# A change to a kernel

A Trainium2 kernel in raw Bass. Each change is traced through the code before it is run; then its result is given, and at the end why.

## The inputs

From the reference program:

~~~python
D_MODEL = 1024
BATCH = 1
SEQ = 2048
DEPTH = 2
DEC_BATCH = 8
DEC_SEQ = 4
PAST_LEN = 2048
PAGE_SIZE = 128
N_AB = (DEPTH + 1) // 2
N_C = DEPTH // 2
EPS = 1e-6
NEG_INF = -1e30
CHUNK = 64
A_HEADS = 8
A_KV_HEADS = 2
A_HEAD_DIM = 64
A_ROPE_DIM = A_HEAD_DIM // 4
ROPE_THETA = 500000.0
IDX_HEADS = 4
IDX_DIM = 64
IDX_ROPE_DIM = IDX_DIM // 4
TOPK_MAX = 256
Q_BLOCK = 128
A_WIDTH = A_HEADS * A_HEAD_DIM
A_KV_WIDTH = A_KV_HEADS * A_HEAD_DIM
IDX_Q_WIDTH = IDX_HEADS * IDX_DIM
B_HEADS = 4
B_QK_DIM = 64
B_V_DIM = 128
B_QK_WIDTH = B_HEADS * B_QK_DIM
B_WIDTH = B_HEADS * B_V_DIM
RET_THETA = 10000.0
C_QK_HEADS = 4
C_V_HEADS = 8
C_QK_DIM = 128
C_V_DIM = 128
C_QK_WIDTH = C_QK_HEADS * C_QK_DIM
C_WIDTH = C_V_HEADS * C_V_DIM
CONV_W = 4
C_CONV_DIM = 2 * C_QK_WIDTH + C_WIDTH
AB_SIZES = (A_WIDTH, A_KV_WIDTH, A_KV_WIDTH, IDX_Q_WIDTH, IDX_DIM, IDX_HEADS, A_WIDTH,
            B_QK_WIDTH, B_QK_WIDTH, B_WIDTH, B_WIDTH)
AB_IN = sum(AB_SIZES)
C_IN = sum(C_SIZES)
def setup_inputs(seed: int = 0) -> dict:
    key = jax.random.key(seed)
    ks = iter(jax.random.split(key, 24))
    def nrm(shape, scale):
        return scale * jax.random.normal(next(ks), shape, F32)
    n_pages = PAST_LEN // PAGE_SIZE
    n_pool = (DEC_BATCH * n_pages * 5) // 4
    page_table = jax.random.permutation(next(ks), n_pool)[:DEC_BATCH * n_pages]
    page_table = page_table.reshape(DEC_BATCH, n_pages).astype(jnp.int32)
    a_log = jnp.log(jax.random.uniform(next(ks), (N_C, C_V_HEADS), F32, 1.0, 16.0))
    dt = jnp.exp(jax.random.uniform(next(ks), (N_C, C_V_HEADS), F32, math.log(1e-3), math.log(1e-1)))
    dt_bias = dt + jnp.log(-jnp.expm1(-dt))
    return {
        'x_prompt': nrm((BATCH, SEQ, D_MODEL), 1.0),
        'x_sample': nrm((DEC_BATCH, DEC_SEQ, D_MODEL), 1.0),
        'cache_k': nrm((N_AB, n_pool, PAGE_SIZE, A_KV_HEADS, A_HEAD_DIM), 1.0),
        'cache_v': nrm((N_AB, n_pool, PAGE_SIZE, A_KV_HEADS, A_HEAD_DIM), 1.0),
        'cache_kidx': nrm((N_AB, n_pool, PAGE_SIZE, IDX_DIM), 1.0),
        'state_ret': nrm((N_AB, DEC_BATCH, B_HEADS, B_QK_DIM, B_V_DIM), 0.3),
        'state_gdn': nrm((N_C, DEC_BATCH, C_V_HEADS, C_QK_DIM, C_V_DIM), 0.1),
        'state_conv': nrm((N_C, DEC_BATCH, CONV_W - 1, C_CONV_DIM), 1.0),
        'page_table': page_table,
        'norm_w': 1.0 + nrm((DEPTH, D_MODEL), 0.02),
        'w_in_ab': nrm((N_AB, D_MODEL, AB_IN), D_MODEL ** -0.5),
        'w_out_ab': nrm((N_AB, AB_OUT, D_MODEL), AB_OUT ** -0.5),
        'gn_ret': 1.0 + nrm((N_AB, B_WIDTH), 0.02),
        'w_in_c': nrm((N_C, D_MODEL, C_IN), D_MODEL ** -0.5),
        'conv_w': nrm((N_C, CONV_W, C_CONV_DIM), CONV_W ** -0.5),
        'a_log': a_log,
        'dt_bias': dt_bias,
        'gdn_norm': 1.0 + nrm((N_C, C_V_DIM), 0.02),
        'w_out_c': nrm((N_C, C_WIDTH, D_MODEL), C_WIDTH ** -0.5),
        'final_norm': 1.0 + nrm((D_MODEL,), 0.02),
    }
def setup_inputs(seed=0):
    import zlib
    import numpy as np
    out = dict(_drawn_inputs(seed))
    spreads = {}
    factors = {'gn_ret': 5.357,
     'gdn_norm': 21.254,
     'final_norm': 8.0,
     'cache_k': 3.282,
     'cache_kidx': 2.733}
    for name, (base, spread) in spreads.items():
        noise = np.random.default_rng([zlib.crc32(name.encode()), seed]).standard_normal(out[name].shape)
        drawn = base * np.exp(spread * noise) if base else spread * noise
        out[name] = __import__('jax').numpy.asarray(drawn.astype(out[name].dtype))
    for name, factor in factors.items():
        out[name] = (out[name] * factor).astype(out[name].dtype)
    return out
~~~

## The kernel

This version passes the check below. Parts that the changes do not touch are left out, as marked.

~~~python
import concourse.bass as bass
from concourse import mybir
from contextlib import ExitStack
import numpy as np
FP = mybir.dt.float32
BF = mybir.dt.bfloat16
I32 = mybir.dt.int32
ALU = mybir.AluOpType
ACT = mybir.ActivationFunctionType
AX = mybir.AxisListType.X
ds = bass.ds
P = 128
D = 1024
KD = D // P
SEQ, DB, DT = 2048, 8, 4
NT = SEQ // P
# ... lines 17 to 36 left out
GROUPS = 4
GT = NT // GROUPS
CH = 512
# ... lines 40 to 42 left out
CC, CIN = 2048, 3088
# ... lines 44 to 84 left out
def after(n):
    return n + START
def link_in(eng, sem):
    n = [0]
    def link(ins=None):
# ... lines 90 to 102 left out
        return pe.matmul(out, src, ident, start=True, stop=True)
# ... lines 104 to 111 left out
        hT = sb("hT", [P, 3, KD, P])
        junk = sb("squares", [P, D])
        pr = sb("pr_out", [P, 2, AW])
        ident = sb("ident0", [P, P])
        nw0 = sb("nw0", [P, KD])
        ssum, rstd, nhalf = sb("ssum0", [P, 2]), sb("rstd0", [P, 2]), sb("nhalf0", [P, 1])
        ptab = sb("ptab0", [1, DB * NPG], I32)
        npool = io["cache_k"].shape[0]
        PT = [ctx.enter_context(nc.psum_tensor("P0T%d" % k, [P, 512], FP)) for k in range(2)]
        PA = [ctx.enter_context(nc.psum_tensor("P0A%d" % k, [P, 512], FP)) for k in range(6)]
# ... lines 122 to 267 left out
                    key_pages(pool, *eighths[t])
# ... lines 269 to 274 stand in the diff
    steps = []
    def add(place, engine, name, *which):
        steps.append((place, engine, name, which))
    for n in range(-4, NT):
# ... lines 279 to 339 left out
        if t >= 0:
# ... lines 341 to 359 left out
# ... lines 360 to 365 stand in the diff
# ... lines 366 to 369 left out
def sample_steps(add):
# ... lines 371 to 389 left out
# ... lines 390 to 395 stand in the diff
    else:
        add(place, "act", "signs", s, k)
        add(place + 1.6, "act", "side", s, k)
        add(place + 3.2, "act", "move", s, k)
def layer0_mixers(nc, io, S):
    ctx = ExitStack()
    with ctx:
        def sb(name, shape, dt=FP):
            return ctx.enter_context(nc.sbuf_tensor(name, shape, dt))
        pra, prb = sb("pra", [P, AW]), sb("prb", [P, ABW - AW])
        hT, wb = sb("hT_ahead", [P, KD, P]), sb("wb", [P, 4, 2, CH])
        kT, ikT = sb("kT", [P, SEQ]), sb("ikT", [P, SEQ])
        vst = sb("vst", [P, NT, P])
        isc = sb("isc", [P, 3, SKEYS])
# ... lines 410 to 413 left out
        ident, cmask = sb("ident", [P, P]), sb("cmask_t", [P, P])
# ... lines 415 to 434 left out
# ... lines 435 to 440 stand in the diff
# ... lines 441 to 451 left out
        def ps(name):
            return ctx.enter_context(nc.psum_tensor(name, [P, 512], FP))
        PX = [ps("PX0"), ps("PX1")]
        PS = [ps("PS0"), ps("PS1")]
        PB = ps("PB")
        PT = [ps("PT0"), ps("PT1")]
        PO = ps("PO")
# ... lines 459 to 463 left out
        COLS = {t: widths(t) for t in range(NT)}
        LAST = {t: len(COLS[t]) - 1 for t in range(NT)}
        PAIRS = [(t, r) for t in range(NT) for r in range(4)]
        def nth(name, *which):
            return after(NTH[(name,) + which])
# ... lines 469 to 481 left out
        def _(pe):
# ... lines 483 to 642 left out
            def turn_o(t):
                pe.wait_ge(S["o_copied"], nth("copy_o", t))
# ... lines 645 to 650 stand in the diff
# ... lines 651 to 664 left out
                elif name == "project":
                    project(*which)
                elif name == "turn_p":
# ... lines 668 to 673 stand in the diff
# ... lines 674 to 681 left out
        def _(act):
# ... lines 683 to 743 left out
            def exponents(t, r):
                act.wait_ge(S["max_ready"], nth("maxima", t, r))
                for a in range(2):
                    row, col = sm[:, 2 * (r % 2) + a, 0:(t + 1) * P], 2 * r + a
                    act.activation(row, row, ACT.Exp, bias=negm[:, t % 2, col:col + 1], scale=HD ** -0.5,
                                   accum_out=rsum[:, t % 2, col:col + 1]).then_inc(S["exp_done"], 1)
# ... lines 750 to 763 left out
            def s_rectify(c):
                w = s_width(c)
                act.wait_ge(S["s_index_ps"], after(c + 1))
                if c >= 2:
                    act.wait_ge(S["s_weight_ps"], after(c - 1))
                act.activation(relu[:, c % 2, 0:w], PS[0][:, 0:w], ACT.Relu, scale=1.0 / 16).then_inc(S["s_relu_done"], 1)
            def copy_o(t):
                act.wait_ge(S["v_done"], nth("times_v", t, 3, LAST[t]))
# ... lines 772 to 777 stand in the diff
# ... lines 778 to 794 left out
                elif name == "keep_b":
                    keep_b(*which)
                elif name == "exp":
# ... lines 798 to 803 stand in the diff
# ... lines 804 to 807 left out
        def _(dve):
            link, fresh = link_in(dve, S["dve_link"])
            def weigh(f, c, j):
                u, w = unit("weigh", f, c, j), COLS[f][c]
                dst = isc[:, f % 3, c * CH:c * CH + w]
# ... lines 813 to 881 left out
                dve.scalar_tensor_tensor(tie, order, need, tie, ALU.is_le, ALU.mult).then_inc(S["ranked"], 1)
# ... lines 883 to 949 left out
                dve.tensor_copy(s_row[:, c * CH:c * CH + w], PS[1][0:SR, 0:w]).then_inc(S["s_scored"], 1)
# ... lines 951 to 1004 left out
            def gn_square(f):
# ... lines 1006 to 1011 stand in the diff
# ... lines 1012 to 1044 left out
                elif name == "s_count":
# ... lines 1046 to 1051 stand in the diff
        def _(pool):
# ... lines 1053 to 1142 left out
                pool.tensor_scalar(s_wsel, s_rep, s_wcol, None, ALU.mult).then_inc(S["s_selected"], 1)
# ... lines 1144 to 1171 left out
        def _(sp):
# ... lines 1173 to 1238 left out
            def store_yb(f):
                sp.wait_ge(S["gn_gated"], nth("gn_gate", f))
                sp.dma_start(io["yab_all"][f * P:(f + 1) * P, 512:1024], yb[:, :]).then_inc(S["yb_stored"], 16)
# ... lines 1242 to 1247 stand in the diff
                elif name == "load_h":
# ... lines 1249 to 1259 left out
                elif name == "s_load":
# ... lines 1261 to 1266 stand in the diff
                    store_ya(*which)
            sp.wait_ge(S["kv_stored"], after(48 * NT))
            sp.wait_ge(S["sample_stored"], after(16))
            sp.wait_ge(S["s_mask_stored"], after(16 * 4 * HB))
# ... lines 1271 to 1276 stand in the diff
    c0_loaded hT_sb hT_stored0 hT_stored1 hT_stored2 idx_kept m_evac m_ps n0_ready pr_stored0 pr_stored1
    ptab0_loaded rstd0_ready ss0_ready value_kept w0_loaded0 w0_loaded1 w0_loaded2 x0_loaded0 x0_loaded1 x0_loaded2 x0_scaled xT_ps"""
LAYER0_SIGNALS = """
    a_gated a_loaded a_out b_copied b_kept b_turned bounded c_loaded causal_ready counted exp_done
    gates_ready gn_centred gn_gated gn_squared gn_summed h_loaded index_ps inverted iw_kept k_copied k_turned
    kdecayed kv_stored mask_ready masked max_ready moved o_copied o_turned over_counted over_ready p_copied p_turned projected
    q_copied q_turned qdecayed ranked relu_done ret_copied ret_masked ret_out_ps ret_state_ps ret_stored
# ... lines 1284 to 1290 stand in the diff
    tanh4 v4_0 v4_1 vm4 vt4 ya4 yab4 yb4 z4_loaded zeroed4 zeroed5"""
# ... lines 1292 to 1298 stand in the diff
    s_raw_ready s_rawT_ps s_cvh_ready s_cvt_ready s_cv_ready s_crow_ps s_crow_ready s_stored"""
# ... lines 1300 to 1304 left out
AHEAD_SIGNALS = """
# ... lines 1306 to 1317 left out
def layer0_samples(nc, io, S):
    ctx = ExitStack()
    with ctx:
        def sb(name, shape, dt=FP):
            return ctx.enter_context(nc.sbuf_tensor(name, shape, dt))
        def ps(name):
            return ctx.enter_context(nc.psum_tensor(name, [P, 512], FP))
# ... lines 1325 to 1340 left out
        ident = sb("ident4", [P, P])
# ... lines 1342 to 1362 left out
        PA = [ps("SA0"), ps("SA1")]
        PS = [ps("SS0"), ps("SS1")]
        PT = [ps("ST0"), ps("ST1")]
# ... lines 1366 to 1713 left out
def layer0_out_and_conv(nc, io, S, ab_all, ident, arena):
    ctx = ExitStack()
    with ctx:
        def sb(name, shape, dt=FP):
            return ctx.enter_context(nc.sbuf_tensor(name, shape, dt))
        def ps(name):
            return ctx.enter_context(nc.psum_tensor(name, [P, 512], FP))
        w_c = sb("w_c", [P, KD, CC])
        w_o = arena[:, W_O:W_CZ].rearrange("p (c d) -> p c d", c=KD)
        w_z = arena[:, W_CZ:Y_T].rearrange("p (c d) -> p c d", c=KD)
        hT = sb("hT2", [P, KD, GT * P])
        rows4 = sb("rows4", [P, 4, D])
        yab, hn, xin, y1 = [rows4[:, i, :] for i in range(4)]
# ... lines 1727 to 1732 left out
        cw = sb("cw", [P, CONV, NBLK])
        nw1 = sb("nw1", [P, KD])
        gn = sb("gn_t", [P, P])
        zg = sb("zg", [P, 512])
        nhalf = sb("nhalf2", [P, 1])
        stat = sb("stat2", [P, 2])
        ssum, rstd = stat[:, 0:1], stat[:, 1:2]
        rep = sb("rep2", [P, SR])
# ... lines 1741 to 1744 left out
        crw = spare[0:3 + DB * 3, :]
# ... lines 1746 to 1749 left out
        kept_rows = space[0:3 + DB * 3, 0:CC]
# ... lines 1751 to 1756 stand in the diff
        PB = [ps("QB0"), ps("QB1")]
# ... lines 1758 to 1761 left out
        cqk, sq, Cc, T, Xs, xtmp, Y = [m[n] for n in ("cqk", "sq", "Cc", "T", "Xs", "xtmp", "Y")]
# ... lines 1763 to 1779 left out
# ... lines 1780 to 1818 stand in the diff
# ... lines 1819 to 1854 left out
            def sample_in():
                sp.wait_ge(S["pre_ready"], after(1))
                for q in range(4):
                    sp.dma_start(s_yab[fold(q), :], io["yab_all"][NEW, 256 * q:256 * q + 256]).then_inc(S["s_yab_loaded"], 16)
                for q in range(4):
                    sp.dma_start(s_xin[fold(q), :], io["x_all"][NEW, 256 * q:256 * q + 256]).then_inc(S["s_x_loaded"], 16)
            def pad_rows():
                empty = io["x_all"][SEQ + SR:ROWS, :]
                for dst in (io["y1_all"][SEQ + SR:ROWS, :], io["zg_all"][SEQ + SR:ROWS, :],
                            io["c_all"][SEQ + SR:ROWS, 0:D], io["c_all"][SEQ + SR:ROWS, D:CC]):
                    sp.dma_start(dst, empty).then_inc(S["pad_stored"], 16)
# ... lines 1866 to 1869 left out
            def sample_z_out():
                sp.wait_ge(S["s_zg_ready"], after(1))
                for q in range(4):
                    sp.dma_start(io["zg_all"][NEW, 256 * q:256 * q + 256], s_zg[fold(q), :]).then_inc(S["s_zg_stored"], 16)
            def sample_rows_out():
                sp.wait_ge(S["s_crow_ready"], after(1))
# ... lines 1876 to 1887 stand in the diff
                    if s:
                        ahead(T, GT - 1 - s if last else 3)
# ... lines 1890 to 1917 stand in the diff
            sp.wait_ge(S["s_zg_stored"], after(64))
            sp.wait_ge(S["s_stored"], after(64))
            for k in range(2):
                sp.wait_ge(S["c_stored%d" % k], after(16 * NBLK // 2 * NT))
# ... lines 1922 to 1937 stand in the diff
                        ins = pe.matmul(PS[n][:, :], yT[:, c, :], w_o[:, c, n * 512:(n + 1) * 512],
                                        start=(c == 0), stop=(c == KD - 1))
                    ins.then_inc(S["y1_ps"], 1)
            def turn_h(T, s):
                pe.wait_ge(S["hn2_ready"], after(T + 1))
                pe.wait_ge(S["hT2_sb"], after(2 * T))
                for u in range(2):
                    for k in range(4):
                        c = 4 * u + k
                        ins = pe.transpose(PB[u][:, k * P:(k + 1) * P], hn[:, c * P:(c + 1) * P], ident[:, :])
                    ins.then_inc(S["hT2_ps"], 1)
            def z_proj(T, s, G, last=False):
# ... lines 1950 to 1957 stand in the diff
                        pe.wait_ge(S["z_free"], after(3 * T + 1))
# ... lines 1959 to 1965 left out
                    if last and n == 1:
# ... lines 1967 to 1979 stand in the diff
# ... lines 1980 to 2076 left out
            def level6_first():
# ... lines 2078 to 2080 left out
                                    start=True, stop=True)
# ... lines 2082 to 2091 stand in the diff
                                            start=(c == 0), stop=(c == KD - 1))
# ... lines 2093 to 2123 left out
                    if b >= 2:
# ... lines 2125 to 2130 left out
                        for s in range(GT):
                            ins = pe.transpose(PA[b % 2][:, s * P:(s + 1) * P], cva[:, b % 2, s * P:(s + 1) * P],
                                               ident[:, :])
# ... lines 2134 to 2148 stand in the diff
                        sample_out_proj()
# ... lines 2150 to 2167 stand in the diff
            pe.wait_ge(S["p6_sb"], after(1))
# ... lines 2169 to 2175 left out
        def _(act):
# ... lines 2177 to 2310 left out
            def ahead(T, s, left):
# ... lines 2312 to 2323 stand in the diff
                    if last and s == GT - 1:
                        sample_squares()
                    z_gate(T, G, last and s == GT - 1)
                blocks(G, last)
                if not last:
# ... lines 2329 to 2344 stand in the diff
                    for k in range(4):
                        c = 4 * u + k
                        h = hT[:, c, s * P:(s + 1) * P]
# ... lines 2348 to 2360 stand in the diff
                act.wait_ge(S["cs_ps"], after(q + 1))
                act.copy(kept_rows[:, q * 512:(q + 1) * 512], PT[q % 2][0:27, :]).then_inc(S["cs_ready"], 1)
        @block.vector
# ... lines 2364 to 2373 stand in the diff
            def z_gate(T):
                for n in range(2):
# ... lines 2376 to 2379 left out
                    dve.wait_ge(S["z_free"], after(3 * T + n + 1))
                    dve.tensor_tensor(zg[:, :].rearrange("p (h d) -> p h d", d=P),
                                      zg[:, :].rearrange("p (h d) -> p h d", d=P),
# ... lines 2383 to 2389 stand in the diff
# ... lines 2390 to 2405 left out
            def sample_conv():
                def taps(k):
                    return s_cw[:, k, :].unsqueeze(2).unsqueeze(3).to_broadcast([P, NBLK, DB, DT])
                def seen(k):
# ... lines 2410 to 2416 stand in the diff
# ... lines 2417 to 2467 left out
            def normed(t):
                dve.wait_ge(S["qk_rs"], after(t + 1))
                dve.wait_ge(S["kt_ready"], after(t))
                dve.wait_ge(S["qkT_ps"], after(2 * t))
                dve.tensor_tensor(qkn, cqk.rearrange("p (h d) -> p h d", d=P),
                                  rs8.unsqueeze(2).to_broadcast([P, GH, P]), ALU.mult).then_inc(S["qkn_ready"], 1)
# ... lines 2474 to 2530 left out
                    dve.tensor_copy(tails[:, b, :], r[:, N:N + 3]).then_inc(S["tail_kept"], 1)
# ... lines 2532 to 2581 left out
            def rows(G, u, b, N):
                dve.wait_ge(S["crow_ps"], after(u + 1))
                dve.wait_ge(S["c_stored%d" % (b % 2)], after(16 * GT * (G * (NBLK // 2) + b // 2)))
                dve.tensor_copy(crow[:, b % 2, 0:N], PA[b % 2][:, 0:N]).then_inc(S["crow_ready"], 1)
# ... lines 2586 to 2602 stand in the diff
            dve.tensor_scalar(cw[:, :, :], cw[:, :, :], 0.5, None, ALU.mult).then_inc(S["const2_ready"], 1)
            dve.tensor_scalar(gn[:, :], gn[:, :], 0.5, None, ALU.mult).then_inc(S["const2_ready"], 1)
# ... lines 2605 to 2618 stand in the diff
# ... lines 2619 to 2723 left out
        cqk, sq, Cc, T, Xs, xtmp, Y = [m[n] for n in ("cqk", "sq", "Cc", "T", "Xs", "xtmp", "Y")]
# ... lines 2725 to 3205 left out
            def normed(t):
                dve.wait_ge(S["qk_rs"], after(t + 1))
                dve.wait_ge(S["kt_ready"], after(t))
                dve.wait_ge(S["qkT_ps"], after(2 * t))
                dve.tensor_tensor(qkn[:, :, :], cqk[:, :].rearrange("p (h d) -> p h d", d=P), col(rs8),
                                  ALU.mult).then_inc(S["qkn_ready"], 1)
# ... lines 3212 to 3428 left out
        ahead = {n: ctx.enter_context(nc.semaphore(n)) for n in AHEAD_SIGNALS.split()}
# ... lines 3430 to 3457 left out
            with nc.sbuf_tensor("ab_all", [P, NT + 1, 16], FP) as ab_all:
# ... lines 3459 to 3504 left out
    io = {}
    for name, a in arrays.items():
        io[name] = nc.dram_tensor(f"in_{name}", a.shape, mybir.dt.from_np(a.dtype), kind="ExternalInput").ap()
    for name, shape in OUTS.items():
        io[name] = nc.dram_tensor(f"out_{name}", shape, FP, kind="ExternalOutput").ap()
# ... lines 3510 to 3519 left out
~~~

## The check

Each version is built for the chip and then run in the instruction-level simulator with its race detector on. The run must end, and the outputs must be finite and agree with the reference within bounds. A version can fail by a data race, a semaphore race, a deadlock, NaN or inf, wrong values, a read of memory that it has not written, or a refusal by the build. The simulator fills memory that was never written with NaN and refuses most reads of bytes that still belong to an earlier tile.

## Change 1, to the kernel above

~~~diff
--- before.py
+++ after.py
@@ -269,6 +269,7 @@
 B_TURN = (1, 2, 0, 3)
 FILL = 4
 TWO_H = 6
+NPRE = 8
 def widths(t):
     return [min(CH, (t + 1) * P - c) for c in range(0, (t + 1) * P, CH)]
 def mixers_order():
@@ -360,6 +361,7 @@
             add(b + 103, "dve", "out_a", t)
             add(b + 104, "sp", "store_ya", t)
     sample_steps(add)
+    out_steps(add)
     steps.sort(key=lambda s: s[0])
     order, nth, count = {}, {}, {}
     for _, engine, name, which in steps:
@@ -390,6 +392,19 @@
     add(-8, "dve", "s_rank")
     for i in range(HB):
         add(60 + 10 * i, "sp", "s_store", i)
+def out_steps(add):
+    add(1292, "sp", "o_weights")
+    for T in range(NPRE):
+        b = 1304.0 + 36.0 * T
+        add(b - 11, "sp", "o_rows", T)
+        add(b - 3, "sp", "o_x", T)
+        for u in range(2):
+            add(b + 6 * u, "pe", "o_turn", T, u)
+            add(b + 6 * u + 1, "act", "o_copy", T, u)
+            for h in range(2):
+                add(b + 12 + 12 * u + 6 * h, "pe", "o_product", T, u, h)
+            add(b + 19.5 + 12 * u, "dve", "o_add", T, u)
+        add(b + 33, "sp", "o_store", T)
 def search_step(add, place, s, k):
     if s % 2 == 0:
         add(place, "dve", "count", s, k)
@@ -435,6 +450,12 @@
         negm, rsum, rinv = sb("negm", [P, 2, AH]), sb("rsum", [P, 2, AH]), sb("rinv", [P, AH])
         iwc = sb("iwc", [P, 2, 4])
         gsum, gsq, grs, nhalf = [sb("gn%d" % i, [P, RH]) for i in range(4)]
+        o_yab, o_x, o_y1 = pra[:, 0:D], prb[:, 0:D], prb[:, D:2 * D]
+        def o_w(c, n):
+            if c < 4:
+                return wb[:, c, n, :]
+            place = (ikT[:, :], isc[:, 1, :])[c // 2 - 2]
+            return place[:, (c % 2) * D + n * CH:(c % 2) * D + (n + 1) * CH]
         s_row = isc[0:SR, 1, :]
         s_halves, s_mid, s_cnt = halves[0:SR, 1, :], mid[0:SR, 1:2], cnt[0:SR, 1:2]
         s_lo, s_hi, s_rng = [lohi[0:SR, 1, i:i + 1] for i in range(3)]
@@ -645,6 +666,29 @@
                 for r in range(4):
                     ins = pe.transpose(PO[:, r * P:(r + 1) * P], oT[:, r * P:(r + 1) * P], ident[:, :])
                 ins.then_inc(S["o_turned"], 1)
+            def o_turn(T, u):
+                pe.wait_ge(S["o_rows_loaded"], after(16 * (T + 1)))
+                if u:
+                    pe.wait_ge(S["oy_copied"], after(2 * T + 1))
+                elif T:
+                    pe.wait_ge(S["o1_ready"], after(2 * T))
+                else:
+                    pe.wait_ge(S["b_kept"], nth("keep_b", NT, 3))
+                for k in range(4):
+                    c = 4 * u + k
+                    ins = pe.transpose(PB[:, k * P:(k + 1) * P], o_yab[:, c * P:(c + 1) * P], ident[:, :])
+                ins.then_inc(S["oy_turned"], 1)
+            def o_product(T, n, h):
+                if h == 0:
+                    if n == 0:
+                        pe.wait_ge(S["oy_copied"], after(2 * T + 2))
+                        pe.wait_ge(S["wo_loaded"], after(16 * KD))
+                    else:
+                        pe.wait_ge(S["o1_ready"], after(2 * T + 1))
+                for c in range(4 * h, 4 * h + 4):
+                    ins = pe.matmul(PB[:, :], hT[:, c, :], o_w(c, n), start=(c == 0), stop=(c == KD - 1))
+                if h:
+                    ins.then_inc(S["o1_ps"], 1)
             for name, which in ORDER["pe"]:
                 if name == "turn_q":
                     turn_q(*which)
@@ -668,6 +712,10 @@
                     turn_p(*which)
                 elif name == "turn_o":
                     turn_o(*which)
+                elif name == "o_turn":
+                    o_turn(*which)
+                elif name == "o_product":
+                    o_product(*which)
                 elif name == "s_turn":
                     s_turn()
                 elif name == "s_blocks":
@@ -772,6 +820,9 @@
                 if t:
                     act.wait_ge(S["o_turned"], nth("turn_o", t - 1))
                 act.copy(oT[:, :], PO[:, :]).then_inc(S["o_copied"], 1)
+            def o_copy(T, u):
+                act.wait_ge(S["oy_turned"], after(2 * T + u + 1))
+                act.copy(hT[:, 4 * u:4 * u + 4, :].rearrange("p c t -> p (c t)"), PB[:, :]).then_inc(S["oy_copied"], 1)
             act.wait_ge(S["c_loaded"], after(16 * 9))
             for name, which in ORDER["act"]:
                 if name == "copy_q":
@@ -798,6 +849,8 @@
                     exponents(*which)
                 elif name == "copy_o":
                     copy_o(*which)
+                elif name == "o_copy":
+                    o_copy(*which)
                 elif name == "s_copy":
                     s_copy(*which)
                 elif name == "s_relu":
@@ -1006,6 +1059,12 @@
                 dve.wait_ge(S["gn_centred"], nth("gn_centre", f))
                 dve.tensor_reduce(gsq[:, :], gq[:, :].rearrange("p (h d) -> p h d", d=RV), AX, ALU.add)\
                    .then_inc(S["gn_squared"], 1)
+            def o_add(T, n):
+                dve.wait_ge(S["o_x_loaded"], after(16 * (T + 1)))
+                dve.wait_ge(S["o1_stored"], after(16 * T))
+                dve.wait_ge(S["o1_ps"], after(2 * T + n + 1))
+                dve.tensor_tensor(o_y1[:, n * CH:(n + 1) * CH], o_x[:, n * CH:(n + 1) * CH], PB[:, :], ALU.add)\
+                   .then_inc(S["o1_ready"], 1)
             dve.wait_ge(S["c_loaded"], after(16 * 9))
             for name, which in ORDER["dve"]:
                 if name == "weigh":
@@ -1046,6 +1105,8 @@
                     s_count(*which)
                 elif name == "s_rank":
                     s_rank()
+                elif name == "o_add":
+                    o_add(*which)
                 else:
                     gn_square(*which)
         @block.gpsimd
@@ -1242,6 +1303,34 @@
             def store_ya(t):
                 sp.wait_ge(S["a_out"], nth("out_a", t))
                 sp.dma_start(io["yab_all"][t * P:(t + 1) * P, 0:512], ya[:, :]).then_inc(S["ya_stored"], 16)
+            def o_weights():
+                sp.wait_ge(S["projected"], nth("project", NT, 3, 3))
+                for c in range(4):
+                    sp.dma_start(wb[:, c, :, :].rearrange("p a w -> p (a w)"), io["w_out_ab"][c * P:(c + 1) * P, :])\
+                      .then_inc(S["wo_loaded"], 16)
+                sp.wait_ge(S["index_ps"], nth("index", NT - 1, LAST[NT - 1], 1))
+                sp.wait_ge(S["ranked"], nth("rank", NT - 3))
+                for c in range(4, KD):
+                    place = (ikT[:, :], isc[:, 1, :])[c // 2 - 2]
+                    sp.dma_start(place[:, (c % 2) * D:(c % 2 + 1) * D], io["w_out_ab"][c * P:(c + 1) * P, :])\
+                      .then_inc(S["wo_loaded"], 16)
+            def o_rows(T):
+                if T == 0:
+                    sp.wait_ge(S["kv_stored"], after(48 * NT))
+                    sp.wait_ge(S["ya_stored"], after(16 * NPRE))
+                    sp.wait_ge(S["yb_stored"], after(16 * NPRE))
+                else:
+                    sp.wait_ge(S["oy_turned"], after(2 * T))
+                sp.dma_start(o_yab, io["yab_all"][T * P:(T + 1) * P, :]).then_inc(S["o_rows_loaded"], 16)
+            def o_x_in(T):
+                if T == 0:
+                    sp.wait_ge(S["sample_stored"], after(16))
+                else:
+                    sp.wait_ge(S["o1_ready"], after(2 * T))
+                sp.dma_start(o_x, io["x_all"][T * P:(T + 1) * P, :]).then_inc(S["o_x_loaded"], 16)
+            def o_store(T):
+                sp.wait_ge(S["o1_ready"], after(2 * T + 2))
+                sp.dma_start(io["y1_all"][T * P:(T + 1) * P, :], o_y1).then_inc(S["o1_stored"], 16)
             for name, which in ORDER["sp"]:
                 if name == "load":
                     load(*which)
@@ -1261,6 +1350,14 @@
                     s_load()
                 elif name == "s_stage":
                     s_stage(*which)
+                elif name == "o_weights":
+                    o_weights()
+                elif name == "o_rows":
+                    o_rows(*which)
+                elif name == "o_x":
+                    o_x_in(*which)
+                elif name == "o_store":
+                    o_store(*which)
                 elif name == "s_store":
                     s_store(*which)
                 else:
@@ -1271,6 +1368,7 @@
             sp.wait_ge(S["ya_stored"], after(16 * NT))
             sp.wait_ge(S["yb_stored"], after(16 * NT))
             sp.wait_ge(S["ret_stored"], after(64))
+            sp.wait_ge(S["o1_stored"], after(16 * NPRE))
 NBLK = CC // P
 CONV = 4
 PROJECT_SIGNALS = """
@@ -1284,7 +1382,8 @@
     ret_updated roped sample_stored scores_ps side_taken signs_sum tanh_done v_done values_kept w_loaded0
     w_loaded1 w_loaded2 w_loaded3 weighed ya_stored yb_stored zeroed
     s_blocks_ps s_bounded s_c_loaded s_copied0 s_copied1 s_index_ps s_mask_ready s_mask_stored s_relu_done s_roped
-    s_rows_loaded s_scored s_selected s_spread_done s_staged0 s_staged1 s_turned s_weight_ps"""
+    s_rows_loaded s_scored s_selected s_spread_done s_staged0 s_staged1 s_turned s_weight_ps
+    o_rows_loaded o_x_loaded oy_turned oy_copied o1_ps o1_ready o1_stored wo_loaded"""
 SAMPLES_SIGNALS = """
     c4_loaded const4 exp4 gr4 gs4 kd4 kt_ps kt_sb new_out nm4 pt4_ps pt4_sb0 pt4_sb1 pv4 q4_ps qbm4 qkb4 qm4
     ra4_ps ra4_sb ro4_ps rope4 rows4_loaded rs4_upd rs_loaded rs_stored s4_mx s4_ps stage0 stage1 su4_ps tails4
@@ -1292,7 +1391,8 @@
 CONV_SIGNALS = """
     blk_ps c2_loaded c_stored0 c_stored1 const2_ready crow_ps crow_ready cs_ps cs_ready cv_ready cv_stored
     cvh_ready cvt_ready hT2_ps hT2_sb hn2_ready pre_kept pre_loaded pre_ps pre_ready raw_ready rstd2_ready
-    ss2_ready tail_kept w2c_loaded w2o_loaded0 w2o_loaded1 w2z_loaded x2_loaded y1_ps y1_ready y1_stored yT_ps
+    ss2_ready tail_kept w2c_loaded0 w2c_loaded1 w2c_loaded2 w2c_loaded3 w2o_loaded0 w2o_loaded1 w2z_loaded0
+    w2z_loaded1 y1_loaded0 y1_loaded1 x2_loaded y1_ps y1_ready y1_stored yT_ps
     yT_sb yab2_loaded z_free z_ps zg_ready zg_stored zt_ready
     pad_stored s_yab_loaded s_x_loaded s_yT_ps s_yT_sb s_y1_ps s_y1_ready s_y1_stored s_ss_ready s_sum_ps
     s_mean_ready s_rstd_ready s_hn_ready s_hT_ps s_hT_sb s_z_ps s_zt_ready s_zg_ready s_zg_stored s_raw_ps
@@ -1751,6 +1851,8 @@
         s_raw, s_cva, s_tmp, s_cvt, s_cvo, s_crow = [space[:, 512 * i:512 * i + 512] for i in range(6)]
         s_x = space[:, 3072:3072 + NBLK * DB * (DT + 3)].rearrange("p (b n t) -> p b n t", n=DB, t=DT + 3)
         tails, pre = kept[:, :, 0:3], kept[:, :, 3:27]
+        def y1_of(T):
+            return xin[:, :] if T < NPRE and T % 2 else y1[:, :]
         PA = [ps("QA0"), ps("QA1")]
         PS = [ps("QS0"), ps("QS1")]
         PT = [ps("QT0"), ps("QT1")]
@@ -1780,39 +1882,47 @@
         Z_CUTS = [(0, 512), (512, 1024), (1024, CIN - CC)]
         @block.sync
         def _(sp):
-            for dst, src in ((ident[:, :], io["ident"]), (nw1[:, :], io["norm1_t"]), (gn[:, :], io["gdn_rows"]),
-                             (cw[:, :, :].rearrange("p k b -> p (k b)"), io["conv_t"]), (rep[:, :], io["rep"])):
-                sp.dma_start(dst, src).then_inc(S["c2_loaded"], 16)
-            sp.dma_start(yab[:, :], io["yab_all"][0:P, :]).then_inc(S["yab2_loaded"], 16)
-            sp.dma_start(crw[0:DB * 3, :], io["state_conv"]).then_inc(S["pre_loaded"], 16)
-            for n in range(2):
-                if n:
-                    sp.dma_start(xin[:, :], io["x_all"][0:P, :]).then_inc(S["x2_loaded"], 16)
+            def y1_in(T):
+                if T >= 2:
+                    sp.wait_ge(S["hn2_ready"], after(T - 1))
+                sp.dma_start(y1_of(T), io["y1_all"][T * P:(T + 1) * P, :]).then_inc(S["y1_loaded%d" % (T % 2)], 16)
+            def w_z_in(n):
+                a, b = (0, 512) if n == 0 else (512, CIN - CC)
                 for c in range(KD):
-                    sp.dma_start(w_o[:, c, n * 512:(n + 1) * 512], io["w_out_ab"][c * P:(c + 1) * P, n * 512:(n + 1) * 512])\
-                      .then_inc(S["w2o_loaded%d" % n], 16)
-            for c in range(KD):
-                sp.dma_start(w_z[:, c, :], io["w_in_c"][c * P:(c + 1) * P, CC:CIN]).then_inc(S["w2z_loaded"], 16)
+                    sp.dma_start(w_z[:, c, a:b], io["w_in_c"][c * P:(c + 1) * P, CC + a:CC + b])\
+                      .then_inc(S["w2z_loaded%d" % n], 16)
+            def w_c_in(n):
+                for c in range(KD):
+                    sp.dma_start(w_c[:, c, n * 512:(n + 1) * 512], io["w_in_c"][c * P:(c + 1) * P, n * 512:(n + 1) * 512])\
+                      .then_inc(S["w2c_loaded%d" % n], 16)
+            def w_o_in():
+                for n in range(2):
+                    for c in range(KD):
+                        sp.dma_start(w_o[:, c, n * 512:(n + 1) * 512],
+                                     io["w_out_ab"][c * P:(c + 1) * P, n * 512:(n + 1) * 512])\
+                          .then_inc(S["w2o_loaded%d" % n], 16)
             def rows_in(T):
-                sp.wait_ge(S["yT_ps"], after(2 * T))
-                sp.dma_start(yab[:, :], io["yab_all"][ds(T * P, P), :]).then_inc(S["yab2_loaded"], 16)
+                sp.wait_ge(S["yT_ps"], after(2 * (T - NPRE)))
+                sp.dma_start(yab[:, :], io["yab_all"][T * P:(T + 1) * P, :]).then_inc(S["yab2_loaded"], 16)
             def x_in(T):
-                sp.wait_ge(S["y1_ready"], after(2 * T))
-                sp.dma_start(xin[:, :], io["x_all"][ds(T * P, P), :]).then_inc(S["x2_loaded"], 16)
+                if T == NPRE:
+                    sp.wait_ge(S["hn2_ready"], after(NPRE))
+                sp.wait_ge(S["y1_ready"], after(2 * (T - NPRE)))
+                sp.dma_start(xin[:, :], io["x_all"][T * P:(T + 1) * P, :]).then_inc(S["x2_loaded"], 16)
             def sub_out(T):
-                sp.wait_ge(S["y1_ready"], after(2 * T + 2))
-                sp.dma_start(io["y1_all"][ds(T * P, P), :], y1[:, :]).then_inc(S["y1_stored"], 16)
+                sp.wait_ge(S["y1_ready"], after(2 * (T - NPRE) + 2))
+                sp.dma_start(io["y1_all"][T * P:(T + 1) * P, :], y1[:, :]).then_inc(S["y1_stored"], 16)
             def z_out(T):
                 for k in range(2):
                     sp.wait_ge(S["zg_ready"], after(2 * T + k + 1))
-                    sp.dma_start(io["zg_all"][ds(T * P, P), k * 512:(k + 1) * 512], zg[:, :])\
+                    sp.dma_start(io["zg_all"][T * P:(T + 1) * P, k * 512:(k + 1) * 512], zg[:, :])\
                       .then_inc(S["zg_stored"], 16)
             def blocks(G, sample):
                 for b in range(NBLK):
                     u = NBLK * G + b
                     sp.wait_ge(S["crow_ready"], after(u + 1))
                     for s in range(GT):
-                        sp.dma_start(io["c_all"][ds((G * GT + s) * P, P), b * P:(b + 1) * P],
+                        sp.dma_start(io["c_all"][(G * GT + s) * P:(G * GT + s + 1) * P, b * P:(b + 1) * P],
                                      crow[:, b % 2, s * P:(s + 1) * P]).then_inc(S["c_stored%d" % (b % 2)], 16)
                     if sample and b == 1:
                         sample_z_out()
@@ -1876,12 +1986,15 @@
                 for q in range(4):
                     sp.dma_start(io["c_all"][NEW, 512 * q:512 * q + 512], s_crow[fold(q), :]).then_inc(S["s_stored"], 16)
             def ahead(T, left):
-                if left >= 1:
+                if left >= 1 and T + 1 >= NPRE:
                     sub_out(T + 1)
-                if left >= 2:
+                if left >= 2 and T + 2 >= NPRE:
                     x_in(T + 2)
                 if left >= 3:
-                    rows_in(T + 3)
+                    if T + 3 >= NPRE:
+                        rows_in(T + 3)
+                    else:
+                        y1_in(T + 3)
             def group(G, last):
                 for s in range(GT):
                     T = G * GT + s
@@ -1890,28 +2003,36 @@
                     if last and s == GT - 1:
                         sample_sub_out()
                     z_out(T)
+                    if T == 1:
+                        sample_in()
+                        pad_rows()
                 if last:
                     delta_in()
                 blocks(G, last)
                 if not last:
                     ahead(G * GT + GT, 3)
-            rows_in(1)
-            sub_out(0)
-            x_in(1)
-            rows_in(2)
-            for c in range(KD):
-                sp.dma_start(w_c[:, c, 0:CC], io["w_in_c"][c * P:(c + 1) * P, 0:CC]).then_inc(S["w2c_loaded"], 16)
-            ahead(0, 3)
-            sample_in()
-            pad_rows()
-            with sp.Fori(0, GROUPS - 1) as G:
-                group(G, False)
-            group(GROUPS - 1, True)
+            sp.dma_start(ident[:, :], io["ident"]).then_inc(S["c2_loaded"], 16)
+            y1_in(0)
+            for dst, src in ((nw1[:, :], io["norm1_t"]), (gn[:, :], io["gdn_rows"]),
+                             (cw[:, :, :].rearrange("p k b -> p (k b)"), io["conv_t"]), (rep[:, :], io["rep"])):
+                sp.dma_start(dst, src).then_inc(S["c2_loaded"], 16)
+            w_z_in(0)
+            y1_in(1)
+            w_z_in(1)
+            sp.dma_start(crw[0:DB * 3, :], io["state_conv"]).then_inc(S["pre_loaded"], 16)
+            y1_in(2)
+            w_c_in(0)
+            y1_in(3)
+            for n in range(1, 4):
+                w_c_in(n)
+            w_o_in()
+            for G in range(GROUPS):
+                group(G, G == GROUPS - 1)
             sp.wait_ge(S["cs_ready"], after(4))
             sp.dma_start(io["conv_prompt"], kept_rows[0:3, :]).then_inc(S["cv_stored"], 16)
             sp.dma_start(io["conv_sample"], kept_rows[3:27, :]).then_inc(S["cv_stored"], 16)
             sp.wait_ge(S["cv_stored"], after(32))
-            sp.wait_ge(S["y1_stored"], after(16 * NT))
+            sp.wait_ge(S["y1_stored"], after(16 * (NT - NPRE)))
             sp.wait_ge(S["zg_stored"], after(32 * NT))
             sp.wait_ge(S["pad_stored"], after(64))
             sp.wait_ge(S["s_y1_stored"], after(64))
@@ -1922,16 +2043,18 @@
         @block.tensor
         def _(pe):
             def turn_y(T):
-                pe.wait_ge(S["yab2_loaded"], after(16 * (T + 1)))
-                pe.wait_ge(S["yT_sb"], after(2 * T))
+                pe.wait_ge(S["yab2_loaded"], after(16 * (T - NPRE + 1)))
+                pe.wait_ge(S["yT_sb"], after(2 * (T - NPRE)))
+                if T == NPRE:
+                    pe.wait_ge(S["pre_ready"], after(1))
                 for u in range(2):
                     for k in range(4):
                         c = 4 * u + k
                         ins = pe.transpose(PT[u][:, k * P:(k + 1) * P], yab[:, c * P:(c + 1) * P], ident[:, :])
                     ins.then_inc(S["yT_ps"], 1)
             def out_proj(T):
-                pe.wait_ge(S["yT_sb"], after(2 * T + 2))
-                pe.wait_ge(S["y1_ready"], after(2 * T))
+                pe.wait_ge(S["yT_sb"], after(2 * (T - NPRE) + 2))
+                pe.wait_ge(S["y1_ready"], after(2 * (T - NPRE)))
                 for n in range(2):
                     pe.wait_ge(S["w2o_loaded%d" % n], after(16 * KD))
                     for c in range(KD):
@@ -1950,8 +2073,8 @@
                 pe.wait_ge(S["hT2_sb"], after(2 * T + 2))
                 if s == 0:
                     pe.wait_ge(S["crow_ready"], after(G * NBLK))
-                pe.wait_ge(S["w2z_loaded"], after(16 * KD))
                 for n, (a, b) in enumerate(Z_CUTS):
+                    pe.wait_ge(S["w2z_loaded%d" % min(n, 1)], after(16 * KD))
                     if n < 2:
                         pe.wait_ge(S["z_free"], after(3 * T))
                     else:
@@ -1967,13 +2090,13 @@
                         sample_turn_h()
             def sample_turn_y():
                 pe.wait_ge(S["s_yab_loaded"], after(64))
-                pe.wait_ge(S["yT_sb"], after(2 * NT))
+                pe.wait_ge(S["yT_sb"], after(2 * (NT - NPRE)))
                 for u in range(2):
                     ins = pe.transpose(PT[0][:, u * P:(u + 1) * P], s_yab[:, u * P:(u + 1) * P], ident[:, :])
                 ins.then_inc(S["s_yT_ps"], 1)
             def sample_out_proj():
                 pe.wait_ge(S["s_yT_sb"], after(1))
-                pe.wait_ge(S["y1_ready"], after(2 * NT))
+                pe.wait_ge(S["y1_ready"], after(2 * (NT - NPRE)))
                 for c in range(KD):
                     for q in range(4):
                         ins = pe.matmul(PS[0][fold(q), 0:256], s_yT[:, c, :], w_o[:, c, 256 * q:256 * q + 256],
@@ -2082,10 +2205,10 @@
                 ins.then_inc(S["p6_ps"], 1)
             def blocks(G, sample):
                 N = GT * P
-                pe.wait_ge(S["w2c_loaded"], after(16 * KD))
                 for b in range(NBLK + 2):
                     u = G * NBLK + b
                     if b < NBLK:
+                        pe.wait_ge(S["w2c_loaded%d" % (b // 4)], after(16 * KD))
                         pe.wait_ge(S["raw_ready"], after(u - 1) if b >= 2 else after(G * NBLK))
                         for c in range(KD):
                             ins = pe.matmul(PB[b % 2][:, 0:N], w_c[:, c, b * P:(b + 1) * P], hT[:, c, 0:N],
@@ -2134,15 +2257,31 @@
                         ins.then_inc(S["crow_ps"], 1)
             def ahead(T, s, left):
                 turn_h(T, s)
-                if left >= 1:
+                if left >= 1 and T + 1 >= NPRE:
                     out_proj(T + 1)
-                if left >= 2:
+                if left >= 2 and T + 2 >= NPRE:
                     turn_y(T + 2)
+            def short_ahead(T, s):
+                if s < GT - 1:
+                    turn_h(T + 1, s + 1)
+                if T + 1 >= NPRE:
+                    out_proj(T + 1)
+                if T + 2 >= NPRE:
+                    turn_y(T + 2)
+            def turn_state():
+                pe.wait_ge(S["pre_loaded"], after(16))
+                for b in range(NBLK):
+                    ins = pe.transpose(PT[1][:, b * 24:(b + 1) * 24], crw[0:24, b * P:(b + 1) * P], ident[0:24, 0:24])
+                ins.then_inc(S["pre_ps"], 1)
             def group(G, last):
                 for s in range(GT):
                     T = G * GT + s
-                    if s:
+                    if T < NPRE:
+                        short_ahead(T, s)
+                    elif s:
                         ahead(T, s, GT - 1 - s if last else 3)
+                    if T == 1:
+                        turn_state()
                     if last and s == GT - 2:
                         sample_turn_y()
                     if last and s == GT - 1:
@@ -2150,18 +2289,9 @@
                     z_proj(T, s, G, last and s == GT - 1)
                 blocks(G, last)
             pe.wait_ge(S["c2_loaded"], after(16 * 5))
-            pe.wait_ge(S["pre_loaded"], after(16))
-            for b in range(NBLK):
-                ins = pe.transpose(PT[1][:, b * 24:(b + 1) * 24], crw[0:24, b * P:(b + 1) * P], ident[0:24, 0:24])
-            ins.then_inc(S["pre_ps"], 1)
-            pe.wait_ge(S["pre_ready"], after(1))
-            turn_y(0)
-            out_proj(0)
-            turn_y(1)
-            ahead(0, 0, 3)
-            with pe.Fori(0, GROUPS - 1) as G:
-                group(G, False)
-            group(GROUPS - 1, True)
+            turn_h(0, 0)
+            for G in range(GROUPS):
+                group(G, G == GROUPS - 1)
             pe.wait_ge(S["tail_kept"], after(NBLK * GROUPS))
             pe.wait_ge(S["pre_kept"], after(1))
             pe.wait_ge(S["s_crow_ready"], after(1))
@@ -2312,12 +2442,23 @@
                 sub_back(T, s)
                 if left >= 1:
                     normed(T + 1)
-                if left >= 2:
+                if left >= 2 and T + 2 >= NPRE:
+                    turned_y(T + 2)
+            def short_ahead(T, s):
+                if s < GT - 1:
+                    sub_back(T + 1, s + 1)
+                    if T + 2 < NPRE:
+                        normed(T + 2)
+                if T + 1 >= NPRE:
+                    normed(T + 1)
+                if T + 2 >= NPRE:
                     turned_y(T + 2)
             def group(G, last):
                 for s in range(GT):
                     T = G * GT + s
-                    if s:
+                    if T < NPRE:
+                        short_ahead(T, s)
+                    elif s:
                         ahead(T, s, GT - 1 - s if last else 3)
                     if last and s == GT - 2:
                         sample_turned_y()
@@ -2329,16 +2470,19 @@
                     ahead(G * GT + GT, 0, 3)
             def turned_y(T):
                 for u in range(2):
-                    act.wait_ge(S["yT_ps"], after(2 * T + u + 1))
+                    act.wait_ge(S["yT_ps"], after(2 * (T - NPRE) + u + 1))
                     act.copy(yT[:, 4 * u:4 * u + 4, :].rearrange("p c t -> p (c t)"), PT[u][:, :])\
                        .then_inc(S["yT_sb"], 1)
             def normed(T):
-                act.wait_ge(S["y1_ready"], after(2 * T + 2))
+                if T < NPRE:
+                    act.wait_ge(S["y1_loaded%d" % (T % 2)], after(16 * (T // 2 + 1)))
+                else:
+                    act.wait_ge(S["y1_ready"], after(2 * (T - NPRE) + 2))
                 act.wait_ge(S["hT2_ps"], after(2 * T))
-                act.activation(hn[:, :], y1[:, :], ACT.Square, accum_out=ssum).then_inc(S["ss2_ready"], 1)
+                act.activation(hn[:, :], y1_of(T), ACT.Square, accum_out=ssum).then_inc(S["ss2_ready"], 1)
                 act.wait_ge(S["ss2_ready"], after(T + 1))
                 act.wait_ge(S["rstd2_ready"], after(T + 1))
-                act.activation(hn[:, :], y1[:, :], ACT.Copy, scale=rstd).then_inc(S["hn2_ready"], 1)
+                act.activation(hn[:, :], y1_of(T), ACT.Copy, scale=rstd).then_inc(S["hn2_ready"], 1)
             def sub_back(T, s):
                 for u in range(2):
                     act.wait_ge(S["hT2_ps"], after(2 * T + u + 1))
@@ -2348,13 +2492,11 @@
                         ins = act.activation(h, PB[u][:, k * P:(k + 1) * P], ACT.Copy, scale=nw1[:, c:c + 1])
                     ins.then_inc(S["hT2_sb"], 1)
             act.wait_ge(S["c2_loaded"], after(16 * 5))
-            turned_y(0)
             normed(0)
-            turned_y(1)
-            ahead(0, 0, 3)
-            with act.Fori(0, GROUPS - 1) as G:
-                group(G, False)
-            group(GROUPS - 1, True)
+            sub_back(0, 0)
+            normed(1)
+            for G in range(GROUPS):
+                group(G, G == GROUPS - 1)
             act.wait_ge(S["s_zg_stored"], after(64))
             act.wait_ge(S["s_y1_stored"], after(64))
             for q in range(4):
@@ -2364,10 +2506,10 @@
         def _(dve):
             link, fresh = link_in(dve, S["dve_link"])
             def residual(T):
-                dve.wait_ge(S["x2_loaded"], after(16 * (T + 1)))
+                dve.wait_ge(S["x2_loaded"], after(16 * (T - NPRE + 1)))
                 for n in range(2):
-                    dve.wait_ge(S["y1_ps"], after(2 * T + n + 1))
-                    dve.wait_ge(S["y1_stored"], after(16 * T))
+                    dve.wait_ge(S["y1_ps"], after(2 * (T - NPRE) + n + 1))
+                    dve.wait_ge(S["y1_stored"], after(16 * (T - NPRE)))
                     dve.wait_ge(S["hn2_ready"], after(T))
                     dve.tensor_tensor(y1[:, n * 512:(n + 1) * 512], xin[:, n * 512:(n + 1) * 512], PS[n][:, :],
                                       ALU.add).then_inc(S["y1_ready"], 1)
@@ -2383,7 +2525,7 @@
                                       gn[:, :].unsqueeze(1).to_broadcast([P, 4, P]), ALU.mult)\
                        .then_inc(S["zg_ready"], 1)
                 dve.wait_ge(S["z_ps"], after(3 * T + 3))
-                dve.tensor_copy(ab_all[:, ds(T, 1), :], PA[0][:, 0:16].unsqueeze(1)).then_inc(S["z_free"], 1)
+                dve.tensor_copy(ab_all[:, T, :], PA[0][:, 0:16]).then_inc(S["z_free"], 1)
             def sample_residual():
                 dve.wait_ge(S["s_x_loaded"], after(64))
                 dve.wait_ge(S["s_y1_ps"], after(1))
@@ -2410,7 +2552,7 @@
                     return s_x[:, :, :, k:k + DT]
                 av = s_cva.rearrange("p (b n t) -> p b n t", n=DB, t=DT)
                 tv = s_tmp.rearrange("p (b n t) -> p b n t", n=DB, t=DT)
-                dve.wait_ge(S["y1_stored"], after(16 * NT))
+                dve.wait_ge(S["y1_stored"], after(16 * (NT - NPRE)))
                 dve.tensor_copy(s_cw[:, :, :].rearrange("p k (u q) -> p k u q", u=4),
                                 cw[:, :, :].rearrange("p k (q u) -> p k u q", u=4))
                 for u in range(4):
@@ -2586,17 +2728,23 @@
             def group(G, last):
                 for s in range(GT):
                     T = G * GT + s
-                    if s and not (last and s == GT - 1):
+                    if s and T + 1 >= NPRE and not (last and s == GT - 1):
                         residual(T + 1)
                     if last and s == GT - 1:
                         sample_residual()
                         sample_mean()
                     z_gate(T)
+                    if T == 1:
+                        keep_state()
                 if last:
                     sample_turned_h()
                 blocks(G, last)
-                if not last:
+                if not last and G * GT + GT + 1 >= NPRE:
                     residual(G * GT + GT + 1)
+            def keep_state():
+                dve.wait_ge(S["pre_ps"], after(1))
+                dve.tensor_copy(pre, PT[1][:, 0:NBLK * 24].rearrange("p (b t) -> p b t", t=24)).then_inc(S["pre_ready"], 1)
+                dve.wait_ge(S["pre_ready"], after(1))
             dve.memset(nhalf[:, :], -0.5).then_inc(S["const2_ready"], 1)
             dve.memset(tails, 0.0).then_inc(S["const2_ready"], 1)
             dve.wait_ge(S["c2_loaded"], after(16 * 5))
@@ -2605,14 +2753,8 @@
             dve.memset(ab_all[:, NT, :], 0.0).then_inc(S["const2_ready"], 1)
             dve.memset(s_stat[:, :], 0.0).then_inc(S["const2_ready"], 1)
             dve.wait_ge(S["const2_ready"], after(6))
-            dve.wait_ge(S["pre_ps"], after(1))
-            dve.tensor_copy(pre, PT[1][:, 0:NBLK * 24].rearrange("p (b t) -> p b t", t=24)).then_inc(S["pre_ready"], 1)
-            dve.wait_ge(S["pre_ready"], after(1))
-            residual(0)
-            residual(1)
-            with dve.Fori(0, GROUPS - 1) as G:
-                group(G, False)
-            group(GROUPS - 1, True)
+            for G in range(GROUPS):
+                group(G, G == GROUPS - 1)
         @block.gpsimd
         def _(pool):
             link, fresh = link_in(pool, S["pool_link"])
~~~

### Trace

1. Inventory, in diff order.
- `NPRE = 8` is added. `out_steps(add)` schedules `o_weights`, `o_rows`, `o_x`, `o_turn`, `o_copy`, `o_product`, `o_add` and `o_store`, from place 1292.
- Views: `o_yab` in `pra`, `o_x` and `o_y1` in `prb`, `o_w` in `wb`, `ikT` and `isc[:, 1]`.
- PE, Act, DVE and SP bodies use bank `PB`, buffer `hT` and eight new semaphores. A final wait on `o1_stored` is added.
- Conv block: `y1_of`, split weight semaphores and `y1_loaded0/1`. Counts of `yT_ps`, `y1_ready`, `y1_stored`, `x2_loaded` and `yab2_loaded` are rebased by NPRE.
- State transposition moves to T == 1, and `sample_in` and `pad_rows` follow z_out(1). Four engines lose Fori. `short_ahead` is added on PE and Act, and `ab_all[:, T, :]` takes a plain index.

2. Do the views fit? The A part is 512+128+128+256+64+4 = 1092 columns, if `AW` is that sum. The remainder of 3140 is 2048, so `prb[:, D:2 * D]` ends exactly at its edge. `pra[:, 0:D]` fits. `wb[:, c]` holds 2*512 = 1024 columns, one row block of w_out. c = 4, 5 take `ikT` halves, and c = 6, 7 take `isc[:, 1]` at 0:1024 and 1024:2048. `SKEYS` is left out, but the row must hold 2048 keys. The DMA writes and the `o_w` reads use the same addresses.

3. Are the weight areas free? `wb` waits `nth("project", NT, 3, 3)`, the last projection. `ikT` waits index(15, 3, 1). `isc` slot 1 last belongs to frame 13, since 13 % 3 = 1 and 14, 15 take 2, 0; `nth("rank", NT - 3)` is frame 13. The printed end of rank increments `ranked` on its last operation. Whether anything reads that slot after rank is left out.

4. Is `pra` free at o_rows(0)? It waits `kv_stored` 48*16, `ya_stored` and `yb_stored` 16*8. Earlier on the same queue o_weights has waited for index(15); matmuls and transposes complete in program order, so earlier PE reads of the index queries are done. Reads of tile 15 by other engines (`values_kept`, `iw_kept`) have no printed wait here; their lines are left out, so this stays a residual doubt rather than a fault.

5. Is `prb` free at o_x(0)? `sample_stored` 16 means the sample rows, written over tile 15 by keep_b(NT, ...), have been read out. Tile 15's readers had to finish before that overwrite. `o_y1` is first written by `o_add`, which waits `o_x_loaded`, so it inherits the same order.

6. Are the DRAM rows ready? `ya` is one buffer and so is `yb`; if each rewrite waits for its previous store, tile 8's increments cannot stand in for tile 7's. Full counts of 128 then cover tiles 0 to 7, the only rows read.

7. `PB` and `hT`, by hand. T = 0: o_turn(0,0) waits keep_b(NT,3). o_copy writes `hT` chunks 0–3 after `oy_turned` 1. o_turn(0,1) waits `oy_copied` 1, and o_copy(0,1) makes it 2. o_product(0,0,0) waits 2 and 128 weights; the h = 1 half ends with `o1_ps` 1. o_add(0,0) gives `o1_ready` 1, on which n = 1 waits, then 2. T = 1: o_turn(1,0) waits 2. T = 7: it waits 14, and its last add reaches 16. Writes and reads of bank PB alternate under waits, so there is no collision. Other PE work between halves does not clear PB's bits unless it uses PB; the printed PB users of this block are all in this chain.

8. SP trips: o_rows(T) waits `oy_turned` 2T, o_x(T) waits `o1_ready` 2T, o_store(T) waits 2T+2. o_store(T-1) and o_x(T) share place b-3; both wait for the same value 2T, so either order works. o_add waits `o1_stored` 16T before rewriting `o_y1`. The exit waits 128, eight stores of 16.

9. Can o_weights at 1292 block the queue? Only if rank(13), index(15) or project(NT) depended on an SP step placed later. The places of those steps are left out, so nothing printed shows a cycle.

10. Operand rules: o_add has one PSUM input and writes SBUF; o_copy reads PSUM on Act; transposes and matmuls write PSUM with fp32 and 512 columns. All are legal.

11. Conv block, loading y1. y1_in(2) waits `hn2_ready` 1 (tile 0 left `y1`), y1_in(3) waits 2. SP ahead(1), (2), (3) give y1_in(4), (5), (6); the trailing ahead(4) gives y1_in(7). Each parity semaphore has one load in flight, because load T follows the normalisation of T-2. normed(7) reads `xin`, waiting `y1_loaded1` 64, four loads.

12. Act sequence: normed 0, back 0, normed 1; T = 0: back 1, normed 2; T = 1: back 2, normed 3; T = 2: back 3, normed 4; T = 3: nothing; blocks; ahead(4): back 4, normed 5; T = 4: back 5, normed 6; T = 5: back 6, normed 7; T = 6: back 7, turned_y(8); T = 7: normed 8, turned_y(9). Every tile occurs once. Tiles 0 to 4 precede blocks(0) and tile 5 follows, the same grouping as before. GpSimd appears to make rstd in left-out lines.

13. PE: turn_h 0 at the start, 1 to 3 in group 0. Is turn_h(4,0) lost? The printed group never called s = 0's ahead after blocks before either, so that call can only be inside the left-out part of blocks; it now does turn_h(4) alone, since 5 < 8. Then 5, 6, 7; turn_y(8) at T = 6; out_proj(8) and turn_y(9) at T = 7; ahead(8,0,3) does turn_h 8, out_proj 9, turn_y 10.

14. DVE: residual(8) at T = 7, residual(9) after blocks(1), then 10 to 15. residual(8) waits `hn2_ready` 8, so tile 6 has left `y1`. x_in(8) waits `hn2_ready` 8 before overwriting tile 7's `xin`. SP gives rows_in(8) at T = 5, x_in(8) at T = 6 and sub_out(8) at T = 7. Stores total 8, and the exit waits 16*8. No cycle appears: out_proj(8) precedes z_proj(7), and residual(8) precedes z_gate(7).

15. `hT` reuse: sub_back(5,1) writes slot 1 after turn_h(5,1), which PE finishes after blocks(0)'s matmuls. PB there is guarded by `hT2_sb` 10.

16. State rows: turn_state at T = 1 writes PT[1], and keep_state copies it after z_gate(1). The first later PT[1] user printed is turn_y(8), which waits `pre_ready`. sample_in waits the same, after z_out(1). What `spare` aliases is left out.

17. Weights: n = 0 waits `w2z_loaded0`; n = 1, 2 wait `w2z_loaded1`, covering 512:1040. blocks waits `w2c_loaded` b // 4 over 512 columns each. Those columns match.

18. Weighing up: no printed line gives a fault. The riskiest new access is the DMA into `pra`/`prb` at tile 0; `prb` is closed by `sp.wait_ge(S["sample_stored"], after(16))`, and `pra` mostly by `kv_stored` and the index wait. If that guard is short, a data race would come first. The forecast is a pass.

Verdict before the run: it passes the check (chance of passing: 73 in 100).

### Result

The version passed the check.

## Why change 1 passed

A near version failed with a semaphore race:

~~~text
SemaphoreRace: Activation (I-25308) waits for semaphore $132 signal32 >= 33, which can be met by SP (I-22503) (incremented it to 33) and also by SP (I-22514) (incremented it to 49): on hardware the wait may pass after either.
~~~

From that version to this one:

~~~diff
--- before.py
+++ after.py
@@ -1393,5 +1393,5 @@
     cvh_ready cvt_ready hT2_ps hT2_sb hn2_ready pre_kept pre_loaded pre_ps pre_ready raw_ready rstd2_ready
     ss2_ready tail_kept w2c_loaded0 w2c_loaded1 w2c_loaded2 w2c_loaded3 w2o_loaded0 w2o_loaded1 w2z_loaded0
-    w2z_loaded1 y1_loaded x2_loaded y1_ps y1_ready y1_stored yT_ps
+    w2z_loaded1 y1_loaded0 y1_loaded1 x2_loaded y1_ps y1_ready y1_stored yT_ps
     yT_sb yab2_loaded z_free z_ps zg_ready zg_stored zt_ready
     pad_stored s_yab_loaded s_x_loaded s_yT_ps s_yT_sb s_y1_ps s_y1_ready s_y1_stored s_ss_ready s_sum_ps
@@ -1886,5 +1886,5 @@
                 if T >= 2:
                     sp.wait_ge(S["hn2_ready"], after(T - 1))
-                sp.dma_start(y1_of(T), io["y1_all"][T * P:(T + 1) * P, :]).then_inc(S["y1_loaded"], 16)
+                sp.dma_start(y1_of(T), io["y1_all"][T * P:(T + 1) * P, :]).then_inc(S["y1_loaded%d" % (T % 2)], 16)
             def w_z_in(n):
                 a, b = (0, 512) if n == 0 else (512, CIN - CC)
@@ -2476,5 +2476,5 @@
             def normed(T):
                 if T < NPRE:
-                    act.wait_ge(S["y1_loaded"], after(16 * (T + 1)))
+                    act.wait_ge(S["y1_loaded%d" % (T % 2)], after(16 * (T // 2 + 1)))
                 else:
                     act.wait_ge(S["y1_ready"], after(2 * (T - NPRE) + 2))
~~~

The easiest place to break is the y1 prefetch, where SP fills two buffers ahead of Activation. In the near version all loads counted on one `y1_loaded`. `y1_in(2)` waits only for `hn2_ready` after(1), which tile 0's normalisation meets, so load 2 can be in flight beside load 1. The message's 33 and 49 are after(32) and after(48) if START is 1: likely the wait of `normed(1)`, with loads 1 and 2 as the two SP increments.

This version increments `S["y1_loaded%d" % (T % 2)]` and waits for `after(16 * (T // 2 + 1))`. Load 3, the next on load 1's semaphore, waits for `hn2_ready` after(2), which comes only once `normed(1)` has passed its own wait. So each semaphore has one load in flight, up to load 7 with count 64.

The deciding rule is in the message, and the Trainium skill's DMA page gives the chip side: DMAs in flight that share a semaphore can fill each other's count, because each engine posts its own increment. Stale y1 rows in the near version on a chip: not run.

The new DMAs into `prb` rest on `sp.wait_ge(S["sample_stored"], after(16))`. Those into `pra` rest on the `kv_stored` and `index_ps` waits.

The trace in hindsight. The forecast was right. Step 11 decided it: it names one load in flight per parity semaphore, which is exactly what the near version lacked. The order "load T follows the normalisation of T-2" stood in both versions; it suffices with one semaphore per parity, and did not with the near version's counts on one `y1_loaded`. Its last count recounts to 16 * 4 = 64. Step 18 ranked the `pra` and `prb` writes as riskiest and did not name the semaphore race, though step 11 had closed it.

Steps 3, 4, 5, 6, 9, 13 and 16 rested partly on left-out lines: readers of the `isc` slot after rank, tile 15's readers of `pra`, the sample rows over `prb`, the rewrite waits of `ya` and `yb`, step places, the call inside `blocks`, and the alias of `spare`. The pass leaves none of these as a simulator failure; for the chip it settles nothing.

To carry over. When a change prefetches by DMA into two alternating buffers, check whether load T+1 is ordered after the wait for load T or after the completion of load T. If it is ordered after neither, add one of these orders or give the two loads separate semaphores, each with its own recounted threshold.
